# A change to a kernel

A Trainium2 kernel in raw Bass. Each change is traced through the code before it is run; then its result is given, and at the end why.

## The inputs

From the reference program:

~~~python
D_MODEL = 2048
BATCH = 1
SEQ = 256
DEPTH = 1
D_MIX = D_MODEL
CONV_WIDTH = D_MIX // 4
CONV_GROUPS = 4
CONV_GROUP_DIM = CONV_WIDTH // CONV_GROUPS
CONV_K = 3
ATTN_HEAD_DIM = 64
ATTN_HEADS = (D_MIX // 4) // ATTN_HEAD_DIM
ATTN_KV_HEADS = 2
ATTN_WIDTH = ATTN_HEADS * ATTN_HEAD_DIM
ATTN_KV_WIDTH = ATTN_KV_HEADS * ATTN_HEAD_DIM
WINDOW = 128
ATTN_BLOCK = 128
GDN_HEAD_DIM = 128
GDN_WIDTH = D_MIX - CONV_WIDTH - ATTN_WIDTH
GDN_HEADS = GDN_WIDTH // GDN_HEAD_DIM
GDN_CONV_K = 4
GDN_CHUNK = 64
D_FF = 4 * D_MODEL
EPS = 1e-6
IN_SPLITS = (CONV_WIDTH, CONV_WIDTH, CONV_WIDTH,
             ATTN_WIDTH, ATTN_KV_WIDTH, ATTN_KV_WIDTH,
             GDN_WIDTH, GDN_WIDTH, GDN_WIDTH, GDN_WIDTH,
             GDN_HEADS, GDN_HEADS)
D_IN = sum(IN_SPLITS)
kernel_name = "hybrid_parallel_heads_conv_swa_gdn"
_drawn_inputs = setup_inputs
def setup_inputs(seed: int = 0) -> dict:
    key = jax.random.key(seed)
    ks = jax.random.split(key, 18)
    f32 = jnp.float32
    def nrm(k, shape, scale):
        return jax.random.normal(k, shape, f32) * scale
    def gain(k, shape):
        return 1.0 + 0.05 * jax.random.normal(k, shape, f32)
    dt = jnp.exp(jax.random.uniform(ks[12], (DEPTH, GDN_HEADS), f32, math.log(1e-3), math.log(1e-1)))
    return {
        "x": nrm(ks[0], (BATCH, SEQ, D_MODEL), 1.0),
        "norm1_g": gain(ks[1], (DEPTH, D_MODEL)),
        "w_in": nrm(ks[2], (DEPTH, D_MODEL, D_IN), D_MODEL ** -0.5),
        "conv_w": nrm(ks[3], (DEPTH, CONV_K, CONV_WIDTH), CONV_K ** -0.5),
        "conv_out_g": gain(ks[4], (DEPTH, CONV_WIDTH)),
        "q_norm_g": gain(ks[5], (DEPTH, ATTN_HEAD_DIM)),
        "k_norm_g": gain(ks[6], (DEPTH, ATTN_HEAD_DIM)),
        "attn_sinks": nrm(ks[7], (DEPTH, ATTN_HEADS), 1.0),
        "attn_out_g": gain(ks[8], (DEPTH, ATTN_WIDTH)),
        "gdn_conv_w": nrm(ks[9], (DEPTH, GDN_CONV_K, 3 * GDN_WIDTH), GDN_CONV_K ** -0.5),
        "gdn_A_log": jnp.log(jax.random.uniform(ks[10], (DEPTH, GDN_HEADS), f32, 1.0, 16.0)),
        "gdn_dt_bias": dt + jnp.log(-jnp.expm1(-dt)),
        "gdn_norm_g": gain(ks[11], (DEPTH, GDN_HEAD_DIM)),
        "w_out": nrm(ks[13], (DEPTH, D_MIX, D_MODEL), D_MIX ** -0.5),
        "norm2_g": gain(ks[14], (DEPTH, D_MODEL)),
        "w_up": nrm(ks[15], (DEPTH, D_MODEL, D_FF), D_MODEL ** -0.5),
        "w_down": nrm(ks[16], (DEPTH, D_FF, D_MODEL), D_FF ** -0.5),
    }
def setup_inputs(seed=0):
    import zlib
    import numpy as np
    out = dict(_drawn_inputs(seed))
    spreads = {}
    factors = {'conv_out_g': 2.78, 'attn_sinks': 64.0, 'attn_out_g': 2.87, 'gdn_norm_g': 2.981}
    for name, (base, spread) in spreads.items():
        noise = np.random.default_rng([zlib.crc32(name.encode()), seed]).standard_normal(out[name].shape)
        drawn = base * np.exp(spread * noise) if base else spread * noise
        out[name] = __import__('jax').numpy.asarray(drawn.astype(out[name].dtype))
    for name, factor in factors.items():
        out[name] = (out[name] * factor).astype(out[name].dtype)
    return out
~~~

## The kernel

This version passes the check below. Parts that the changes do not touch are left out, as marked.

~~~python
from contextlib import ExitStack
from math import log
import concourse.bass as bass
from concourse import mybir
F32 = mybir.dt.float32
F32R = mybir.dt.float32r
ALU = mybir.AluOpType
ACT = mybir.ActivationFunctionType
AX_X = mybir.AxisListType.X
P = 128
EPS = 1e-6
NEG = -1e30
LOWEST = -3e38
LN_EXP = "natural_log_exp_and_others"
SILU = "silu_and_others"
def build(nc, x, norm1_g, w_in, conv_w, conv_out_g, q_norm_g, k_norm_g, attn_sinks, attn_out_g,
          gdn_conv_w, gdn_A_log, gdn_dt_bias, gdn_norm_g, w_out, norm2_g, w_up, w_down, out):
    S, D = x.shape[1], x.shape[2]
    FF = w_up.shape[2]
    MT = S // P
    KT = D // P
    NB = 512
    CT = NB // P
    KPC = 2
    CPB = KT // KPC
    RING = 4
    AHEAD = 3
    assert S == 256 and D == 2048 and FF % NB == 0 and MT == 2
    CONV_W = D // 4
    HA, DA = attn_sinks.shape[1], q_norm_g.shape[1]
    KV = 2
    HG, DG = gdn_A_log.shape[1], gdn_norm_g.shape[1]
    GDN_W = HG * DG
    assert DG == P and 2 * DA == P and HG == 8 and HA == 8 and CONV_W == NB and HA * DA == NB
    AT_Q = 3 * CONV_W
    AT_K = AT_Q + HA * DA
    KVW = 2 * KV * DA
    GD_Q = AT_K + KVW
    GD_K, GD_V, GD_Z = GD_Q + GDN_W, GD_Q + 2 * GDN_W, GD_Q + 3 * GDN_W
    GD_B = GD_Q + 4 * GDN_W
    BA = 2 * HG
    BLOCKS = [("kv", AT_K), ("aq", AT_Q),
# ... lines 43 to 46 left out
    NBLK = len(BLOCKS)
    AT_KV, AT_AQ, AT_CC, AT_CX, AT_CB, AT_Z = 0, 1, 8, 9, 10, 11
    QUADS = [1, 0, 2, 3]
    CPG = CT // KPC
    NCB = D // NB
    C_OUT = NBLK * CPB
    C_MLP = C_OUT + len(QUADS) * NCB * CPG
    C_LAST_QUAD = C_MLP - NCB * CPG
    FB = FF // NB
    C_LOOP = C_MLP + CPB
    PER = CPB + NCB * CPG
    TURNS = FB - 1
    C_LAST = C_LOOP + PER * TURNS
    CHUNKS = C_LAST + NCB * CPG
    G_MLP = len(QUADS) * NCB
    assert PER % RING == 0 and C_LOOP % RING == 0
    A_KV = CPB + 1
    A_Q = 2 * CPB
    A_HEADS = A_Q + 3
    A_STEPS = 8
    A_NORM = A_HEADS + KV * A_STEPS
    GDN_START = [5 * CPB + 6, 5 * CPB + 6 + 28]
    SILU_AT = [5 * CPB + 2, 8 * CPB + 2]
    LEVELS = 7
    HP = P // 2
    def after(b):
        return CPB * (b + 1)
    with ExitStack() as ctx:
        def sb(name, shape, dt=F32):
            return ctx.enter_context(nc.sbuf_tensor(name, shape, dt))
        def sem(name):
            return ctx.enter_context(nc.semaphore(name))
# ... lines 79 to 84 left out
        mix_hi = sb("mix_hi", [P, KT, S], F32R)
        mix_lo = sb("mix_lo", [P, KT, S], F32R)
        qkv = [[sb(f"gdn_{n}{b}", [P, CT, S]) for n in "kqv"] for b in range(2)]
        tok = sb("tok", [P, MT, NB])
        fm_a = sb("fm_a", [P, CT, S])
# ... lines 90 to 121 left out
        main = ctx.enter_context(nc.psum_tensor("main", [P, 2, MT, NB], F32))
        side = ctx.enter_context(nc.psum_tensor("side", [P, 4, NB], F32))
        N1, N2, CW, CO, AO, GN, QG, KG = KT + 23, 0, KT, KT + 12, KT + 16, KT + 20, KT + 21, KT + 22
        NROWS_B = KG + 1
        GC_TILES = 3 * GDN_W // P
        raw_loaded = [sem(f"raw_loaded{i}") for i in range(RING)]
        hi_ready, lo_ready, chunk_done = sem("hi_ready"), sem("lo_ready"), sem("chunk_done")
# ... lines 129 to 136 left out
        h_turned, h_hi_ready, h_lo_ready = (sem(n) for n in ("h_turned", "h_hi_ready", "h_lo_ready"))
# ... lines 138 to 149 left out
        z_silu, z_prod = sem("z_silu"), sem("z_prod")
# ... lines 151 to 161 left out
        hid_relu, hid_turned, hid_sq, hid_hi, hid_lo = (sem(n) for n in (
            "hid_relu", "hid_turned", "hid_sq", "hid_hi", "hid_lo"))
# ... lines 164 to 169 left out
        def flat(t):
            return t.rearrange("p a b -> p (a b)")
        def pair_ps(i):
            return main[:, i].rearrange("p m n -> p (m n)")
        def side_ps(i):
            return side[:, 2 * i:2 * i + 2].rearrange("p m n -> p (m n)")
        def tiles(t, n):
            return t.rearrange("p (a b) -> p a b", a=n)
        def over(t, n):
            return t.unsqueeze(1).to_broadcast([P, n, t.shape[1]])
        def along(t, w):
            return t.unsqueeze(2).to_broadcast([P, t.shape[1], w])
        att_k = buf[1][:, 0:NB]
        vals = tiles(buf[1][:, NB:NB + MT * KV * DA], MT)
        p1 = tiles(buf[2][:], 4)
        p0 = tiles(half[0][:], 4)
        def turn_ps(which, j):
            if which == 0:
                return (side_ps(0), pair_ps(1), side_ps(1), side_ps(0))[j]
            return side_ps(1)
        def block_ps(b):
            return side_ps(0) if b == NBLK - 1 else pair_ps(b % 2)
        def tap(b, k, t):
            first = {"gq": 0, "gk": HG, "gv": 2 * HG}[BLOCKS[b][0]]
            return k * GC_TILES + first + CT * ((b - 2) // 3) + t
        def raw_value(c):
            return 16 * (c // RING + 1) + 16 * min(c // RING + 1, CPB // RING)
        block = ctx.enter_context(nc.Block())
        @block.sync
        def _(sp):
            def load(c, slot, src):
                if c is not None:
                    sp.wait_ge(lo_ready, c)
                sp.dma_start(raw[:, slot], src).then_inc(raw_loaded[slot], 16)
            for c in range(C_OUT):
                b, k = c // CPB, c % CPB
                kind, col = BLOCKS[b]
                rows = slice(KPC * k, KPC * (k + 1))
                if c < NCB:
                    sp.dma_start(x_sb[:, :, c * NB:(c + 1) * NB],
                                 x_dram[:, :, c * NB:(c + 1) * NB]).then_inc(x_loaded[c], 16)
                free = c - RING + 1 if c >= RING else None
                if kind == "kv":
                    if free is not None:
                        sp.wait_ge(lo_ready, free)
                    sp.dma_start(raw[:, c % RING, :, 0:KVW],
                                 win_v[:, rows, col:col + KVW]).then_inc(raw_loaded[c % RING], 16)
                    sp.dma_start(raw[:, c % RING, :, KVW:KVW + BA],
                                 win_v[:, rows, GD_B:GD_B + BA]).then_inc(raw_loaded[c % RING], 16)
                else:
                    load(free, c % RING, win_v[:, rows, col:col + NB])
# ... lines 221 to 241 left out
            for n in range(NCB):
                sp.wait_ge(group_added, G_MLP + NCB * (FB - 1) + n + 1)
                sp.dma_start(out_dram[:, :, n * NB:(n + 1) * NB],
                             x_sb[:, :, n * NB:(n + 1) * NB]).then_inc(out_stored, 16)
            sp.wait_ge(out_stored, 16 * NCB)
        N_CONST = 16 + 3 * (LEVELS - 1)
        @block.gpsimd
        def _(pool):
            steps = [0]
            def step(ins):
                steps[0] += 1
                ins.then_inc(const_step, 1)
                pool.wait_ge(const_step, steps[0])
            def where(t, base, pattern, mult, fill, op=ALU.is_ge):
                step(pool.affine_select(out=t, in_=t, compare_op=op, fill=fill, base=base,
                                        pattern=pattern, channel_multiplier=mult))
# ... lines 258 to 292 left out
            for b in range(2):
# ... lines 294 to 302 left out
                pool.tensor_tensor(tiles(buf[0][:], units), tiles(buf[0][:], units),
                                   along(flat(gcum[:, h]), P), ALU.subtract).then_inc(gdn_rm2, 1)
                pool.wait_ge(gdn_AT, b + 1)
                pool.tensor_tensor(tiles(buf[1][:], units), tiles(buf[4], units),
                                   over(level[:, 0], units), ALU.mult).then_inc(gdn_tmp, 1)
                pool.wait_ge(gdn_tmp, b + 1)
                pool.tensor_tensor(tiles(buf[7], units), over(ident[:], units),
                                   tiles(buf[1][:], units), ALU.subtract).then_inc(gdn_MT0, 1)
                for l in range(1, LEVELS - 1):
                    if l == 1:
# ... lines 313 to 320 left out
        def _(act):
            def hi(loaded, slot, n=NB, used=None):
                act.wait_ge(raw_loaded[slot], loaded)
                if used is not None:
                    act.wait_ge(chunk_done, used)
                act.activation(w_hi[:, slot, :, 0:n], raw[:, slot, :, 0:n], ACT.Copy).then_inc(hi_ready, 1)
            def hi_of(c):
                if c < CHUNKS:
                    hi(raw_value(c), c % RING, KVW + BA if c < CPB else NB, c - RING + 1 if c >= RING else None)
            def inverse_root(ps, tmp, scale, waited, value, ln_sem, out_sem, bias=0.0):
                act.wait_ge(waited, value)
                act.activation(tmp, ps, ACT.Ln, scale=scale, bias=eps_col[:, 0:1]).then_inc(ln_sem, 1)
                act.wait_ge(ln_sem, value)
                act.activation(tmp, tmp, ACT.Exp, scale=-0.5, bias=bias).then_inc(out_sem, 1)
            def square(which, n):
                q = which * NCB + n
                if which == 0:
                    act.wait_ge(x_loaded[n], 16)
                else:
                    act.wait_ge(group_added, G_MLP - NCB + n + 1)
                if q > 0:
                    act.wait_ge(ss_act, q)
                act.activation(fm_a[:, 0:2].rearrange("p a b -> p (a b)"), x_sb[:, 0, n * NB:(n + 1) * NB],
                               ACT.Square, accum_out=ss[:, 0, n:n + 1]).then_inc(ss_act, 1)
            def scale_of_tokens(which):
                act.wait_ge(ssum_ready, which + 1)
                act.activation(rstd[:], ssum[:], ACT.Ln, scale=1.0 / D, bias=eps_col[:, 0:1]).then_inc(rstd_ln, 1)
                act.wait_ge(rstd_ln, which + 1)
                act.activation(rstd[:], rstd[:], ACT.Exp, scale=-0.5).then_inc(rstd_ready, 1)
            def piece(which, j):
                act.wait_ge(h_turned, which * NCB + j + 1)
                ps = turn_ps(which, j)
                for t in range(CT):
                    k = CT * j + t
                    g = (N2 if which else N1) + k
                    last = act.activation(h_hi[:, k], ps[:, t * S:(t + 1) * S], ACT.Copy, scale=cols_b[:, g:g + 1])
                last.then_inc(h_hi_ready, 1)
            def mixed(order, first, src, gain, waited, value):
                act.wait_ge(waited, value)
                if gain is None:
                    act.activation(mix_hi[:, first:first + CT], src[:], ACT.Copy).then_inc(mix_hi_ready, 1)
                    return
                for t in range(CT):
                    last = act.activation(mix_hi[:, first + t], src[:, t], ACT.Copy,
                                          scale=cols_b[:, gain + t:gain + t + 1])
                last.then_inc(mix_hi_ready, 1)
            def copy_block(b):
                act.wait_ge(chunk_done, after(b))
                if b == 0:
                    act.wait_ge(rstd_ready, 1)
                for m in range(MT):
                    ps, scale = main[:, b % 2, m], rstd[:, m:m + 1]
                    if b == AT_KV:
                        keys = ps[:, 0:KV * DA].rearrange("p (k d) -> p k d", d=DA)
# ... lines 375 to 377 left out
                        act.activation(vals[:, m], ps[:, KV * DA:KVW], ACT.Copy, scale=scale)
                        last = act.activation(ba[:, m], ps[:, KVW:KVW + BA], ACT.Copy, scale=scale)
                    else:
                        last = act.activation(tok[:, m], ps, ACT.Copy, scale=scale)
                last.then_inc(blk_copied, 1)
            def side_work(c):
                for b in range(NBLK):
                    if c == after(b):
                        copy_block(b)
                for n in range(NCB):
                    if c == C_LAST_QUAD + CPG * n + CPG - 1:
                        square(1, n)
                    if c == C_LAST_QUAD + CPG * n + CPG + 2:
                        piece(1, n)
                if c == C_MLP + 3:
                    scale_of_tokens(1)
                if c == A_KV + 1:
                    act.wait_ge(blk_turned, 1)
                    act.activation(buf[4][:, 0:NB], pair_ps(0)[:, 0:NB], ACT.Square).then_inc(att_sq, 1)
                if c == A_KV + 2:
                    inverse_root(side[:, 0], buf[4][:, 0:NB], 1.0 / DA, att_sum, 1, att_ln, att_rs)
                if c == A_KV + 3:
                    act.wait_ge(gate_dve, 3)
                    act.activation(sc[3][:], sc[0][:], ACT.Exp)
                    act.activation(sc[4][:], sc[2][:], ACT.Exp)
# ... lines 403 to 460 left out
                if c == after(AT_CC) + 1:
                    act.wait_ge(blk_turned, AT_CC + 1)
                    act.activation(flat(fm_a[:]), pair_ps(AT_CC % 2), ACT.Copy).then_inc(cm_a, 1)
                if c == after(AT_CX) + 2:
                    act.wait_ge(cm_prod, 1)
# ... lines 466 to 480 left out
                for i in range(2):
                    b = AT_Z + i
                    if c == after(b) + 1:
                        act.wait_ge(blk_turned, b + 1)
                        if i == 1:
                            act.wait_ge(mix_lo_ready, 3)
                        act.activation(flat(fm_a[:]), block_ps(b), ACT.Silu).then_inc(z_silu, 1)
                    if c == after(b) - (3, 2)[i]:
                        act.preload_act_table_set(SILU)
# ... lines 490 to 493 left out
                if c == GDN_START[1] + 26:
                    act.wait_ge(gdn_o1ps, 2)
                    act.wait_ge(gdn_r1, 2)
                    act.dma_start(x_sb[:], x_dram).then_inc(x_back, 16)
            def gdn(i, s):
                k_t, q_t, v_t = qkv[i]
                if s == 0:
                    act.wait_ge(silu_done, 3 * (i + 1))
                    if i:
                        act.wait_ge(gdn_on, i)
                    act.activation(buf[2][:], flat(k_t[:]), ACT.Square).then_inc(gdn_sq, 1)
                    act.activation(buf[3][:], flat(q_t[:]), ACT.Square).then_inc(gdn_sq, 1)
                if s == 1:
                    inverse_root(side_ps(0), buf[2][:], 1.0, gdn_sum, 2 * i + 1, gdn_ln, gdn_rs)
                if s == 2:
                    inverse_root(side_ps(1), buf[3][:], 1.0, gdn_sum, 2 * i + 2, gdn_ln, gdn_rs, bias=q_scale[:, 0:1])
                if s == 3:
                    act.wait_ge(gdn_grow, i + 1)
                    act.activation(tiles(half[0][:], CT),
                                   side_ps(0).rearrange("p (h m t) -> p h m t", h=CT, m=MT)[:, :, 1],
                                   ACT.Exp).then_inc(gdn_eg, 1)
                if s == 5:
                    act.wait_ge(gdn_rm2, i + 1)
                    act.activation(buf[0][:], buf[0][:], ACT.Exp).then_inc(gdn_dec, 1)
                if s == 9:
                    act.wait_ge(gdn_Mps, i + 1)
                    act.wait_ge(gdn_kbe, 2 * i + 2)
                    act.activation(buf[3][:], side_ps(0), ACT.Copy).then_inc(gdn_M0, 1)
                for l in range(1, LEVELS):
                    if s == 8 + 2 * l:
                        if l > 1:
                            act.wait_ge(gdn_MTps, 5 * i + l - 1)
                            act.activation(buf[7], side_ps(1), ACT.Copy).then_inc(gdn_MT, 1)
                        act.wait_ge(gdn_Y, 6 * i + l)
                        if l < LEVELS - 1:
                            act.activation(buf[2][:], side_ps(0), ACT.Copy).then_inc(gdn_Ysb, 1)
                        else:
                            act.activation(buf[2][HP:P, 0:NB], side[HP:P, 0], ACT.Copy).then_inc(gdn_Ysb, 1)
                if s == 22:
                    act.wait_ge(gdn_v0ps, i + 1)
                    act.activation(half[4][:], side[:, 0], ACT.Copy).then_inc(gdn_v0, 1)
                if s == 25:
                    act.wait_ge(gdn_v1ps, i + 1)
                    act.activation(half[4][:], side[:, 0], ACT.Copy).then_inc(gdn_v1, 1)
                if s == 26:
                    act.wait_ge(gdn_o1ps, i + 1)
                    act.activation(q_t[:, :, P:S], tiles(side[:, 1], CT), ACT.Copy).then_inc(gdn_o1, 1)
                    act.wait_ge(gdn_o1, i + 1)
                    act.wait_ge(gdn_o0, i + 1)
                    act.activation(buf[2][:], flat(q_t[:]), ACT.Square).then_inc(gdn_osq, 1)
                if s == 27:
                    inverse_root(side_ps(1), buf[2][:], 1.0 / DG, gdn_osum, i + 1, gdn_oln, gdn_ors)
            act.dma_start(rows_n, norm1_g.rearrange("o (t n) -> (o t) n", n=P)).then_inc(norm1_loaded, 16)
            act.preload_act_table_set(LN_EXP)
            hi_of(0)
            act.wait_ge(cols_ready, 1)
            for j in range(NCB):
                piece(0, j)
                if 0 < j < AHEAD:
                    hi_of(j)
            act.wait_ge(const_step, 3)
            for c in range(C_LOOP):
                hi_of(c + AHEAD)
                if c < NCB:
                    square(0, c)
                if c == NCB + 1:
                    scale_of_tokens(0)
                side_work(c)
            def relu(value):
                act.wait_ge(chunk_done, value)
                for m in range(MT):
                    last = act.activation(tok[:, m], side[:, m], ACT.Relu, scale=rstd[:, m:m + 1])
                last.then_inc(hid_relu, 1)
            def square_hidden(value):
                act.wait_ge(hid_turned, value)
                act.activation(flat(fm_a[:]), side_ps(1), ACT.Square).then_inc(hid_sq, 1)
            def hidden_hi(value):
                act.wait_ge(hid_sq, value)
                act.activation(mix_hi[:, 0:CT], fm_a[:], ACT.Copy).then_inc(hid_hi, 1)
            relu(C_LOOP)
            square_hidden(1)
            with act.Fori(0, TURNS) as it:
                for s in range(PER):
                    c = C_LOOP + s + AHEAD
                    hi(it * (16 * PER // RING) + raw_value(c), c % RING, NB, it * PER + (c - RING + 1))
                    if s == 0:
                        hidden_hi(it + 1)
                    if s == CPB:
                        relu(it * PER + (C_LOOP + CPB))
                    if s == CPB + 4:
                        act.wait_ge(hid_lo, it + 1)
                        square_hidden(it + 2)
            act.wait_ge(chunk_done, C_LAST)
            act.wait_ge(hid_sq, FB)
            for j in range(2):
                act.activation(mix_hi[:, KPC * j:KPC * (j + 1)], fm_a[:, KPC * j:KPC * (j + 1)],
                               ACT.Copy).then_inc(hid_hi, 1)
            for c in range(C_LAST, CHUNKS):
                hi_of(c + AHEAD)
        @block.vector
        def _(dve):
            def lo(ready, slot, n=NB):
                dve.wait_ge(hi_ready, ready)
                dve.tensor_tensor(w_lo[:, slot, :, 0:n], raw[:, slot, :, 0:n],
                                  w_hi[:, slot, :, 0:n].bitcast(F32), ALU.subtract).then_inc(lo_ready, 1)
            def lo_of(c):
                if c < CHUNKS:
                    lo(c + 1, c % RING, KVW + BA if c < CPB else NB)
            def square(which, n):
                q = which * NCB + n
                if which == 0:
                    dve.wait_ge(x_loaded[n], 16)
                else:
                    dve.wait_ge(group_added, G_MLP - NCB + n + 1)
                if q > 0:
                    dve.wait_ge(ss_dve, q)
                cols = x_sb[:, 1, n * NB:(n + 1) * NB]
                dve.tensor_tensor_reduce(fm_a[:, 2:4].rearrange("p a b -> p (a b)"), cols, cols, 1.0, 0.0,
                                         ALU.mult, ALU.add, ss[:, 1, n:n + 1]).then_inc(ss_dve, 1)
            def sum_of_squares(which):
                dve.wait_ge(ss_act, NCB * (which + 1))
                dve.wait_ge(ss_dve, NCB * (which + 1))
                dve.tensor_reduce(ssum[:], ss[:], AX_X, ALU.add).then_inc(ssum_ready, 1)
            def piece(which, j):
                dve.wait_ge(h_hi_ready, which * NCB + j + 1)
                ps = turn_ps(which, j)
                for t in range(CT):
                    k = CT * j + t
                    g = (N2 if which else N1) + k
                    last = dve.scalar_tensor_tensor(h_lo[:, k], ps[:, t * S:(t + 1) * S], cols_b[:, g:g + 1],
                                                    h_hi[:, k].bitcast(F32), ALU.mult, ALU.subtract)
                last.then_inc(h_lo_ready, 1)
            def mixed(order, first, src, gain):
                dve.wait_ge(mix_hi_ready, order + 1)
                if gain is None:
                    dve.tensor_tensor(mix_lo[:, first:first + CT], src[:],
                                      mix_hi[:, first:first + CT].bitcast(F32), ALU.subtract).then_inc(mix_lo_ready, 1)
                    return
                for t in range(CT):
                    last = dve.scalar_tensor_tensor(mix_lo[:, first + t], src[:, t], cols_b[:, gain + t:gain + t + 1],
                                                    mix_hi[:, first + t].bitcast(F32), ALU.mult, ALU.subtract)
                last.then_inc(mix_lo_ready, 1)
            def add_group(done, pair, n):
                dve.wait_ge(chunk_done, done)
                cols = x_sb[:, :, n * NB:(n + 1) * NB]
                dve.tensor_tensor(cols, main[:, pair], cols, ALU.add).then_inc(group_added, 1)
            def add_group_of(c):
                g = (c - C_OUT) // CPG
                add_group(c + 1, (g + 1) % 2, g % NCB)
            gates = [0]
            def gate_op(ins):
                gates[0] += 1
                ins.then_inc(gate_dve, 1)
                dve.wait_ge(gate_dve, gates[0])
            def side_work(c):
                if C_OUT <= c < C_MLP and c % CPG == CPG - 1:
                    if c == C_OUT + CPG - 1:
                        dve.wait_ge(x_back, 16)
                    add_group_of(c)
                for n in range(NCB):
                    if c == C_LAST_QUAD + CPG * n + CPG - 1:
                        square(1, n)
                    if c == C_LAST_QUAD + CPG * n + CPG + 2:
                        piece(1, n)
                if c == C_MLP + 2:
                    sum_of_squares(1)
                if c == 3:
                    dve.wait_ge(cols_turned, 3)
                    dve.tensor_copy(cols_b[:, 0:NROWS_B], side[:, 3, 0:NROWS_B]).then_inc(cols_ready, 1)
                    dve.tensor_copy(cols_a[:], side[:, 3, P:P + 96]).then_inc(cols_ready, 1)
                if c == A_KV + 2:
                    dve.wait_ge(att_rs, 1)
                    dve.scalar_tensor_tensor(att_k, pair_ps(0)[:, 0:NB], cols_b[:, KG:KG + 1], buf[4][:, 0:NB],
                                             ALU.mult, ALU.mult).then_inc(att_qk, 1)
                    dve.wait_ge(att_qk, 1)
# ... lines 669 to 731 left out
                        dve.reciprocal(rden[:], dsum[:]).then_inc(att_den, 1)
                        dve.wait_ge(att_den, 2 * kv + 2)
                        dve.tensor_tensor(p1, p1, along(rden[:, 0:4], S), ALU.mult)
                        dve.tensor_tensor(p0, p0, along(rden[:, 4:8], P), ALU.mult).then_inc(att_p, 1)
                    if c == a + 6:
                        dve.wait_ge(att_pT, kv + 1)
                        dve.tensor_copy(half[1][:], side[:, 2]).then_inc(att_pT0, 1)
                if c == A_NORM + 1:
                    dve.wait_ge(att_rs, 3)
                    dve.tensor_tensor(flat(fm_b[:]), flat(fm_b[:]), buf[4], ALU.mult).then_inc(att_on, 1)
                if c == A_NORM + 2:
                    mixed(0, CT, fm_b, AO)
                for b in range(2, 8):
                    j = c - after(b)
                    if 1 <= j <= 3:
                        if j == 1:
                            dve.wait_ge(conv_first, b - 1)
                        else:
                            dve.wait_ge(conv_step, 3 * (b - 2) + j - 1)
                        dst = qkv[(b - 2) // 3][(b - 2) % 3]
                        for t in range(CT):
                            w = tap(b, 3 - j, t)
                            last = dve.scalar_tensor_tensor(dst[:, t, j:S], pair_ps(b % 2)[:, t * S:(t + 1) * S - j],
                                                            cols_a[:, w:w + 1], dst[:, t, j:S], ALU.mult, ALU.add)
                        last.then_inc(conv_step, 1)
                        if j == 3:
                            dve.wait_ge(conv_step, 3 * (b - 1))
                            dve.engine_nop().then_inc(pair_free, 1)
                for i in range(2):
                    gdn(i, c - GDN_START[i])
                if c == after(AT_CX) + 1:
                    dve.wait_ge(blk_turned, AT_CX + 1)
                    dve.wait_ge(cm_a, 1)
                    dve.tensor_tensor(flat(fm_a[:]), pair_ps(AT_CX % 2), flat(fm_a[:]), ALU.mult).then_inc(cm_prod, 1)
                    dve.wait_ge(cm_prod, 1)
                    dve.engine_nop().then_inc(pair_free, 1)
                for j in (1, 2):
                    if c == after(AT_CX) + 1 + j:
                        if j == 1:
                            dve.wait_ge(cm_first, 1)
                        else:
                            dve.wait_ge(cm_step, 1)
                        for t in range(CT):
                            w = CW + (2 - j) * CT + t
                            last = dve.scalar_tensor_tensor(fm_b[:, t, j:S], fm_a[:, t, 0:S - j], cols_b[:, w:w + 1],
                                                            fm_b[:, t, j:S], ALU.mult, ALU.add)
                        last.then_inc(cm_step, 1)
                if c == after(AT_CC) + 1:
                    dve.wait_ge(cm_a, 1)
                    dve.engine_nop().then_inc(pair_free, 1)
                if c == after(AT_CB) + 1:
                    dve.wait_ge(blk_turned, AT_CB + 1)
                    dve.wait_ge(cm_step, 2)
                    dve.tensor_tensor(flat(fm_b[:]), pair_ps(AT_CB % 2), flat(fm_b[:]), ALU.mult).then_inc(cm_out, 1)
                if c == after(AT_CB) + 4:
                    dve.wait_ge(cm_rs, 1)
                    dve.engine_nop().then_inc(pair_free, 1)
                    dve.tensor_tensor(flat(fm_b[:]), flat(fm_b[:]), flat(tok[:]), ALU.mult).then_inc(cm_on, 1)
                if c == after(AT_CB) + 5:
                    mixed(1, 0, fm_b, CO)
                for i in range(2):
                    b = AT_Z + i
                    if b == NBLK - 1 and c == after(b) + 1:
                        dve.wait_ge(blk_copied, NBLK)
                        dve.engine_nop().then_inc(pair_free, 1)
                    if c == after(b) + 2:
                        dve.wait_ge(z_silu, i + 1)
                        if b < NBLK - 1:
                            dve.engine_nop().then_inc(pair_free, 1)
                        dve.wait_ge(gdn_on, i + 1)
                        dve.tensor_tensor(flat(fm_a[:]), flat(fm_a[:]), flat(qkv[i][1][:]), ALU.mult).then_inc(z_prod, 1)
                    if c == after(b) + 3:
                        mixed(2 + i, 2 * CT + CT * i, fm_a, None)
            def gdn(i, s):
                k_t, q_t, v_t = qkv[i]
                units = 2 * CT
                h = slice(4 * i, 4 * i + 4)
                if s == 2:
                    dve.wait_ge(gdn_rs, 2 * i + 1)
                    dve.tensor_tensor(flat(k_t[:]), flat(k_t[:]), buf[2][:], ALU.mult).then_inc(gdn_kn, 1)
                if s == 3:
# ... lines 813 to 815 left out
                    if i == 0:
                        dve.wait_ge(att_scores, KV)
                    else:
                        dve.wait_ge(gdn_Y, 6 * i)
                    dve.tensor_tensor(tiles(buf[0][:], units), tiles(side_ps(0), units), over(upper_add[:], units),
# ... lines 821 to 848 left out
                for l in range(1, LEVELS):
                    if s == 9 + 2 * l:
                        dve.wait_ge(gdn_upd, 6 * i + l)
                        if l < LEVELS - 1:
                            if l == 1:
                                dve.wait_ge(gdn_M0, i + 1)
                            dve.tensor_tensor(buf[3][:], buf[3][:], side_ps(1), ALU.subtract).then_inc(gdn_M, 1)
                        else:
                            dve.tensor_scalar(tiles(buf[7], units)[0:HP, :, HP:P], tiles(side[:, 2], units)[0:HP],
                                              -1.0, None, ALU.mult).then_inc(gdn_MTlast, 1)
# ... lines 859 to 862 left out
                if s == 24:
                    dve.wait_ge(gdn_kSps, i + 1)
                    vb = buf[6].rearrange("p (h m t) -> p h m t", h=CT, m=MT)[:, :, 1]
                    dve.tensor_tensor(tiles(half[0][:], CT), vb, tiles(side[:, 3], CT), ALU.subtract).then_inc(gdn_r1, 1)
                if s == 27:
                    dve.wait_ge(gdn_ors, i + 1)
                    dve.scalar_tensor_tensor(flat(q_t[:]), flat(q_t[:]), cols_b[:, GN:GN + 1], buf[2][:],
                                             ALU.mult, ALU.mult).then_inc(gdn_on, 1)
            dve.wait_ge(cols_turned, 1)
            dve.tensor_copy(cols_b[:, N1:N1 + KT], main[:, 0, 0, 0:KT]).then_inc(cols_ready, 1)
            lo_of(0)
            for j in range(NCB):
                piece(0, j)
                if 0 < j < AHEAD:
                    lo_of(j)
            for c in range(C_LOOP):
                lo_of(c + AHEAD)
                if c < NCB:
                    square(0, c)
                if c == NCB:
                    sum_of_squares(0)
                side_work(c)
            def hidden_lo(value):
                dve.wait_ge(hid_hi, value)
                dve.tensor_tensor(mix_lo[:, 0:CT], fm_a[:], mix_hi[:, 0:CT].bitcast(F32),
                                  ALU.subtract).then_inc(hid_lo, 1)
            with dve.Fori(0, TURNS) as it:
                for s in range(PER):
                    lo(it * PER + (C_LOOP + s + AHEAD + 1), (s + AHEAD) % RING)
                    if s == 0:
                        hidden_lo(it + 1)
                    if s >= CPB and (s - CPB) % CPG == CPG - 1:
                        n = (s - CPB) // CPG
                        add_group(it * PER + (C_LOOP + s + 1), (G_MLP + n + 1) % 2, n)
            for j in range(2):
                half_tiles = slice(KPC * j, KPC * (j + 1))
                dve.wait_ge(hid_hi, FB + j)
                dve.tensor_tensor(mix_lo[:, half_tiles], fm_a[:, half_tiles],
                                  mix_hi[:, half_tiles].bitcast(F32), ALU.subtract).then_inc(hid_lo, 1)
            for c in range(C_LAST, CHUNKS):
                lo_of(c + AHEAD)
                if (c - C_LAST) % CPG == CPG - 1:
                    n = (c - C_LAST) // CPG
                    add_group(c + 1, (G_MLP + n + 1) % 2, n)
        @block.tensor
        def _(pe):
            def chunk(ready, slot, lhs, k, banks, n, first, last):
                hi_t, lo_t = lhs
                pe.wait_ge(lo_ready, ready)
                for j in range(KPC):
                    for m in range(MT):
                        a_hi = hi_t[:, k + j, m * P:(m + 1) * P]
                        a_lo = lo_t[:, k + j, m * P:(m + 1) * P]
                        w_h, w_l = w_hi[:, slot, j, 0:n], w_lo[:, slot, j, 0:n]
                        o = banks[:, m, 0:n]
                        end = last and j == KPC - 1
                        pe.matmul(o, a_hi, w_h, start=first and j == 0, stop=False)
                        pe.matmul(o, a_hi, w_l, start=False, stop=False)
                        ins = pe.matmul(o, a_lo, w_h, start=False, stop=end)
                ins.then_inc(chunk_done, 1)
            h_t, mix_t = (h_hi, h_lo), (mix_hi, mix_lo)
            def turn_piece(which, j):
                if which == 0:
                    pe.wait_ge(x_loaded[j], 16)
                    if j == 3:
                        pe.wait_ge(h_lo_ready, 1)
                else:
                    pe.wait_ge(group_added, G_MLP - NCB + j + 1)
                    if j > 0:
                        pe.wait_ge(h_lo_ready, NCB + j)
                ps = turn_ps(which, j)
                for t in range(CT):
                    for m in range(MT):
                        ins = pe.transpose(ps[:, t * S + m * P:t * S + (m + 1) * P],
                                           x_sb[:, m, (CT * j + t) * P:(CT * j + t + 1) * P], ident[:])
                ins.then_inc(h_turned, 1)
            def turn_block(b):
                pe.wait_ge(blk_copied, b + 1)
                if b == NBLK - 1:
                    pe.wait_ge(gdn_o1, 2)
                ps = block_ps(b)
                if b == AT_KV:
                    for k in range(KV):
                        for m in range(MT):
                            ins = pe.transpose(ps[:, k * S + m * P:k * S + (m + 1) * P],
                                               tok[:, m, k * P:(k + 1) * P], ident[:])
                else:
                    for t in range(CT):
                        for m in range(MT):
                            ins = pe.transpose(ps[:, t * S + m * P:t * S + (m + 1) * P],
                                               tok[:, m, t * P:(t + 1) * P], ident[:])
                ins.then_inc(blk_turned, 1)
            def sums(ps, weights, src, n=2):
                for j in range(n):
                    ins = pe.matmul(ps[:, j * NB:(j + 1) * NB], weights[:], src[:, j * NB:(j + 1) * NB],
                                    start=True, stop=True)
                return ins
            def side_work(c):
                for b in range(NBLK):
                    if c == (A_KV if b == AT_KV else after(b)):
                        turn_block(b)
                for n in range(NCB):
                    if c == C_LAST_QUAD + CPG * n + CPG + 1:
                        turn_piece(1, n)
                if c == 2:
                    pe.wait_ge(h_lo_ready, 3)
                    pe.wait_ge(rows_loaded, 16 * 9)
                    pe.transpose(side[:, 3, 0:NROWS_B], rows_b[0:NROWS_B, :],
                                 ident[0:NROWS_B, 0:NROWS_B]).then_inc(cols_turned, 1)
                    pe.wait_ge(convw_loaded, 16)
                    pe.transpose(side[:, 3, P:P + 96], rows_a, ident[0:96, 0:96]).then_inc(cols_turned, 1)
                if c == A_KV + 1:
                    pe.wait_ge(att_sq, 1)
                    pe.wait_ge(const_step, N_CONST)
                    sums(side[:, 0], pair_ones, buf[4], 1).then_inc(att_sum, 1)
# ... lines 978 to 1029 left out
                if c == after(AT_CB) + 2:
                    pe.wait_ge(cm_sq, 1)
                    sums(pair_ps(AT_CB % 2), ones, flat(tok[:])).then_inc(cm_sum, 1)
            def gdn(i, s):
                k_t, q_t, v_t = qkv[i]
                units = [(h, m) for h in range(CT) for m in range(MT)]
                def unit(t, h, m):
                    return t[:, (2 * h + m) * P:(2 * h + m + 1) * P]
                def head(t, h):
                    return t[:, h * P:(h + 1) * P]
                def column(t, h, m):
                    return t[:, 4 * i + h, m:m + 1].to_broadcast([P, P])
# ... lines 1042 to 1158 left out
            pe.wait_ge(norm1_loaded, 16)
            pe.transpose(main[:, 0, 0, 0:KT], rows_n, ident[0:KT, 0:KT]).then_inc(cols_turned, 1)
            for j in range(NCB):
                turn_piece(0, j)
            pe.wait_ge(cols_ready, 1)
            for c in range(C_OUT):
# ... lines 1165 to 1167 left out
                if b == 0:
                    pe.wait_ge(h_lo_ready, k * KPC // CT + 1)
                n = KVW + BA if b == AT_KV else NB
                chunk(c + 1, c % RING, h_t, k * KPC, main[:, b % 2], n, k == 0, k == CPB - 1)
                side_work(c)
            for c in range(C_OUT, C_MLP):
                g, k = (c - C_OUT) // CPG, (c - C_OUT) % CPG
                if k == 0:
                    if g < 2:
                        pe.wait_ge(pair_free, NBLK - 1 + g)
                    else:
                        pe.wait_ge(group_added, g - 1)
                    if g % NCB == 0:
                        pe.wait_ge(mix_lo_ready, g // NCB + 1)
                chunk(c + 1, c % RING, mix_t, QUADS[g // NCB] * CT + k * KPC, main[:, (g + 1) % 2], NB,
                      k == 0, k == CPG - 1)
                side_work(c)
            def turn_hidden(value):
                pe.wait_ge(hid_relu, value)
                for t in range(CT):
                    for m in range(MT):
                        ins = pe.transpose(side_ps(1)[:, t * S + m * P:t * S + (m + 1) * P],
                                           tok[:, m, t * P:(t + 1) * P], ident[:])
                ins.then_inc(hid_turned, 1)
            for k in range(CPB):
                pe.wait_ge(h_lo_ready, NCB + k * KPC // CT + 1)
                chunk(C_MLP + k + 1, (C_MLP + k) % RING, h_t, k * KPC, side[:, 0:2], NB, k == 0, k == CPB - 1)
                side_work(C_MLP + k)
            turn_hidden(1)
            with pe.Fori(0, TURNS) as it:
                pe.wait_ge(hid_relu, it + 1)
                for s in range(CPB):
                    chunk(it * PER + (C_LOOP + s + 1), s % RING, h_t, s * KPC, side[:, 0:2], NB,
                          s == 0, s == CPB - 1)
                pe.wait_ge(hid_lo, it + 1)
                for s in range(CPB, PER):
                    n, k = (s - CPB) // CPG, (s - CPB) % CPG
                    if k == 0:
                        pe.wait_ge(group_added, it * NCB + (G_MLP + n - 1))
                    chunk(it * PER + (C_LOOP + s + 1), s % RING, mix_t, k * KPC, main[:, (G_MLP + n + 1) % 2], NB,
                          k == 0, k == CPG - 1)
                    if s == CPB + 2:
                        turn_hidden(it + 2)
            for c in range(C_LAST, CHUNKS):
                n, k = (c - C_LAST) // CPG, (c - C_LAST) % CPG
                if n == 0:
                    pe.wait_ge(hid_lo, FB + k)
                if k == 0:
                    pe.wait_ge(group_added, G_MLP + NCB * (FB - 1) + n - 1)
                chunk(c + 1, c % RING, mix_t, k * KPC, main[:, (G_MLP + n + 1) % 2], NB, k == 0, k == CPG - 1)
_INS = ["x", "norm1_g", "w_in", "conv_w", "conv_out_g", "q_norm_g", "k_norm_g", "attn_sinks", "attn_out_g",
        "gdn_conv_w", "gdn_A_log", "gdn_dt_bias", "gdn_norm_g", "w_out", "norm2_g", "w_up", "w_down"]
def kernel(**inputs):
    import numpy as np
    import concourse.bacc as bacc
    from concourse.bass_utils import run_bass_kernel_spmd
    nc = bacc.Bacc("TRN2", target_bir_lowering=False, num_devices=1)
    arrays, args = {}, []
    for name in _INS:
        a = np.ascontiguousarray(inputs[name])
        arrays[f"in_{name}"] = a
        args.append(nc.dram_tensor(f"in_{name}", a.shape, mybir.dt.from_np(a.dtype), kind="ExternalInput").ap())
    args.append(nc.dram_tensor("out_0", inputs["x"].shape, F32, kind="ExternalOutput").ap())
    build(nc, *args)
    r = run_bass_kernel_spmd(nc, [arrays], core_ids=[0])
    return r.results[0]["out_0"]
~~~

## The check

Each version is built for the chip and then run in the instruction-level simulator with its race detector on. The run must end, and the outputs must be finite and agree with the reference within bounds. A version can fail by a data race, a semaphore race, a deadlock, NaN or inf, wrong values, a read of memory that it has not written, or a refusal by the build. The simulator fills memory that was never written with NaN and refuses most reads of bytes that still belong to an earlier tile. The race detector takes semaphore waits and drains, with what follows from them, as order. Queue order serves between TensorE's matmuls and transposes, except in the row-tile case below; on another engine it does not order a compute instruction's write after an earlier compute instruction's read, whatever the distance. It also counts as data races, when nothing orders them, two engines on one PSUM bank and 32-partition quadrant, reads included; two matmuls from different row tiles of one tiling mode into one bank and quadrant; and two Pool instructions in which different Q7 cores both read or both write the same 16 partitions, the cores being counted from each operand's start partition. A wait on an engine's compute instruction covers its earlier compute instructions. Most reads of SBUF or PSUM bytes last written under another tensor's name are refused, padding included.

## Change 1, to the kernel above

~~~diff
--- before.py
+++ after.py
@@ -186,7 +186,9 @@
         def turn_ps(which, j):
             if which == 0:
                 return (side_ps(0), pair_ps(1), side_ps(1), side_ps(0))[j]
-            return side_ps(1)
+            return (side_ps(1), side_ps(0), side_ps(1), side_ps(1))[j]
+        def turn_slot(n):
+            return C_LAST_QUAD + CPG * n + CPG + (1 if n < NCB - 1 else 2)
         def block_ps(b):
             return side_ps(0) if b == NBLK - 1 else pair_ps(b % 2)
         def tap(b, k, t):
@@ -387,7 +389,7 @@
                 for n in range(NCB):
                     if c == C_LAST_QUAD + CPG * n + CPG - 1:
                         square(1, n)
-                    if c == C_LAST_QUAD + CPG * n + CPG + 2:
+                    if c == turn_slot(n) + 1:
                         piece(1, n)
                 if c == C_MLP + 3:
                     scale_of_tokens(1)
@@ -553,12 +555,15 @@
                     hi_of(j)
             act.wait_ge(const_step, 3)
             for c in range(C_LOOP):
-                hi_of(c + AHEAD)
+                if c < CPB or c >= C_OUT:
+                    hi_of(c + AHEAD)
                 if c < NCB:
                     square(0, c)
                 if c == NCB + 1:
                     scale_of_tokens(0)
                 side_work(c)
+                if CPB <= c < C_OUT:
+                    hi_of(c + AHEAD)
             def relu(value):
                 act.wait_ge(chunk_done, value)
                 for m in range(MT):
@@ -583,10 +588,9 @@
                     if s == CPB + 4:
                         act.wait_ge(hid_lo, it + 1)
                         square_hidden(it + 2)
-            act.wait_ge(chunk_done, C_LAST)
             act.wait_ge(hid_sq, FB)
             for j in range(2):
-                act.activation(mix_hi[:, KPC * j:KPC * (j + 1)], fm_a[:, KPC * j:KPC * (j + 1)],
+                act.activation(mix_hi[:, CT + KPC * j:CT + KPC * (j + 1)], fm_a[:, KPC * j:KPC * (j + 1)],
                                ACT.Copy).then_inc(hid_hi, 1)
             for c in range(C_LAST, CHUNKS):
                 hi_of(c + AHEAD)
@@ -653,7 +657,7 @@
                 for n in range(NCB):
                     if c == C_LAST_QUAD + CPG * n + CPG - 1:
                         square(1, n)
-                    if c == C_LAST_QUAD + CPG * n + CPG + 2:
+                    if c == turn_slot(n) + 1:
                         piece(1, n)
                 if c == C_MLP + 2:
                     sum_of_squares(1)
@@ -741,6 +745,8 @@
                     dve.tensor_tensor(flat(fm_b[:]), flat(fm_b[:]), buf[4], ALU.mult).then_inc(att_on, 1)
                 if c == A_NORM + 2:
                     mixed(0, CT, fm_b, AO)
+                for i in range(2):
+                    gdn(i, c - GDN_START[i])
                 for b in range(2, 8):
                     j = c - after(b)
                     if 1 <= j <= 3:
@@ -757,8 +763,6 @@
                         if j == 3:
                             dve.wait_ge(conv_step, 3 * (b - 1))
                             dve.engine_nop().then_inc(pair_free, 1)
-                for i in range(2):
-                    gdn(i, c - GDN_START[i])
                 if c == after(AT_CX) + 1:
                     dve.wait_ge(blk_turned, AT_CX + 1)
                     dve.wait_ge(cm_a, 1)
@@ -791,7 +795,7 @@
                     mixed(1, 0, fm_b, CO)
                 for i in range(2):
                     b = AT_Z + i
-                    if b == NBLK - 1 and c == after(b) + 1:
+                    if b == NBLK - 1 and c == after(b):
                         dve.wait_ge(blk_copied, NBLK)
                         dve.engine_nop().then_inc(pair_free, 1)
                     if c == after(b) + 2:
@@ -876,12 +880,15 @@
                 if 0 < j < AHEAD:
                     lo_of(j)
             for c in range(C_LOOP):
-                lo_of(c + AHEAD)
+                if c < CPB or c >= C_OUT:
+                    lo_of(c + AHEAD)
                 if c < NCB:
                     square(0, c)
                 if c == NCB:
                     sum_of_squares(0)
                 side_work(c)
+                if CPB <= c < C_OUT:
+                    lo_of(c + AHEAD)
             def hidden_lo(value):
                 dve.wait_ge(hid_hi, value)
                 dve.tensor_tensor(mix_lo[:, 0:CT], fm_a[:], mix_hi[:, 0:CT].bitcast(F32),
@@ -895,10 +902,10 @@
                         n = (s - CPB) // CPG
                         add_group(it * PER + (C_LOOP + s + 1), (G_MLP + n + 1) % 2, n)
             for j in range(2):
-                half_tiles = slice(KPC * j, KPC * (j + 1))
+                last_tiles = slice(CT + KPC * j, CT + KPC * (j + 1))
                 dve.wait_ge(hid_hi, FB + j)
-                dve.tensor_tensor(mix_lo[:, half_tiles], fm_a[:, half_tiles],
-                                  mix_hi[:, half_tiles].bitcast(F32), ALU.subtract).then_inc(hid_lo, 1)
+                dve.tensor_tensor(mix_lo[:, last_tiles], fm_a[:, KPC * j:KPC * (j + 1)],
+                                  mix_hi[:, last_tiles].bitcast(F32), ALU.subtract).then_inc(hid_lo, 1)
             for c in range(C_LAST, CHUNKS):
                 lo_of(c + AHEAD)
                 if (c - C_LAST) % CPG == CPG - 1:
@@ -928,8 +935,10 @@
                         pe.wait_ge(h_lo_ready, 1)
                 else:
                     pe.wait_ge(group_added, G_MLP - NCB + j + 1)
-                    if j > 0:
-                        pe.wait_ge(h_lo_ready, NCB + j)
+                    if j == 1:
+                        pe.wait_ge(z_silu, 2)
+                    if j > 1:
+                        pe.wait_ge(h_lo_ready, NCB + j - (j == 2))
                 ps = turn_ps(which, j)
                 for t in range(CT):
                     for m in range(MT):
@@ -962,7 +971,7 @@
                     if c == (A_KV if b == AT_KV else after(b)):
                         turn_block(b)
                 for n in range(NCB):
-                    if c == C_LAST_QUAD + CPG * n + CPG + 1:
+                    if c == turn_slot(n):
                         turn_piece(1, n)
                 if c == 2:
                     pe.wait_ge(h_lo_ready, 3)
@@ -1190,7 +1199,7 @@
                                            tok[:, m, t * P:(t + 1) * P], ident[:])
                 ins.then_inc(hid_turned, 1)
             for k in range(CPB):
-                pe.wait_ge(h_lo_ready, NCB + k * KPC // CT + 1)
+                pe.wait_ge(h_lo_ready, NCB + max(k * KPC // CT + 1, 2))
                 chunk(C_MLP + k + 1, (C_MLP + k) % RING, h_t, k * KPC, side[:, 0:2], NB, k == 0, k == CPB - 1)
                 side_work(C_MLP + k)
             turn_hidden(1)
@@ -1214,7 +1223,7 @@
                     pe.wait_ge(hid_lo, FB + k)
                 if k == 0:
                     pe.wait_ge(group_added, G_MLP + NCB * (FB - 1) + n - 1)
-                chunk(c + 1, c % RING, mix_t, k * KPC, main[:, (G_MLP + n + 1) % 2], NB, k == 0, k == CPG - 1)
+                chunk(c + 1, c % RING, mix_t, CT + k * KPC, main[:, (G_MLP + n + 1) % 2], NB, k == 0, k == CPG - 1)
 _INS = ["x", "norm1_g", "w_in", "conv_w", "conv_out_g", "q_norm_g", "k_norm_g", "attn_sinks", "attn_out_g",
         "gdn_conv_w", "gdn_A_log", "gdn_dt_bias", "gdn_norm_g", "w_out", "norm2_g", "w_up", "w_down"]
 def kernel(**inputs):
~~~

### Trace

1. Hunks in order.
- `turn_ps`: second-norm pieces use side banks 2-3, 0-1, 2-3, 2-3. New `turn_slot`.
- ACT `piece(1, n)` moves to `turn_slot(n) + 1`.
- ACT `hi_of(c + AHEAD)` follows `side_work(c)` for 8 <= c < 104.
- ACT tail: the `chunk_done` wait is dropped and `mix_hi` tiles 4-7 replace 0-3.
- DVE `piece` slots move. `gdn` goes ahead of the conv taps. `pair_free` of block 12 moves to c == after(12). `lo_of` moves like `hi_of`, and the tail `mix_lo` tiles move.
- PE: waits in `turn_piece`, turn slots, the `h_lo_ready` wait of the MLP chunks, and tail chunks on tiles 4-7.

2. Constants: CPB 8, CPG 2, NCB 4, NBLK 13, C_OUT 104, C_LAST_QUAD 128, C_MLP 136, C_LOOP 144, FB 16, PER 16, TURNS 15, C_LAST 384, G_MLP 16. `turn_slot` gives 131, 133, 135, 138, and the pieces run at 132, 134, 136, 139. `turn_slot` sits in the scope of `build` ahead of all blocks, so every engine body sees it.

3. Does `turn_piece(1, 1)` overwrite banks 0-1 while they are still read? The last tenant is `turn_block(12)`, since `block_ps(12)` is `side_ps(0)`. Its reader is ACT's `activation(flat(fm_a[:]), block_ps(b), ACT.Silu).then_inc(z_silu, 1)` at c = 105, the second `z_silu` increment. PE has `pe.wait_ge(z_silu, 2)`. Older readers such as `gdn_v1` precede `gdn_o1`, on which `turn_block(12)` waited for 2. The removed wait on `h_lo_ready` 5 protected banks 2-3, which piece 1 no longer uses.

4. Turn 2 (c = 135) writes banks 2-3, last read by piece 0. The wait is `NCB + j - (j == 2)` = 5, which DVE posts at the end of piece 0; DVE had waited on `h_hi_ready`, so ACT's read is inside it. Turn 3 (c = 138) waits for 7, the end of piece 2. Both match the bank's previous tenant. Pieces 1 and 2 can be in flight together, but in different banks. Within a piece, DVE starts after ACT's increment, so the two never share a bank unordered.

5. MLP chunk 136 writes `side[:, 0:2]`, where piece 1 now lies. Its wait is NCB + max(1, 2) = 6, the end of piece 1 on DVE. For k = 4 the wait is 7, and for k = 6 (c = 142) it is 8. Turn 3 is issued after chunk 138, four chunks before its value is demanded, in banks 2-3 while the accumulation runs in 0-1. By the Trainium skill's PSUM page, `first_mm` clears bits only in the bank it writes, so the transposes do not disturb the open groups. `turn_hidden(1)` reuses banks 2-3 after chunk 143, past the wait for 8.

6. Can that stretch lock? DVE at c = 136 does `lo_of(139)`, then piece 2, which needs ACT's piece 2 and the turn at 135. That turn needs `group_added` 15 (DVE c = 133) and `h_lo_ready` 5 (DVE c = 132). Turn 3 needs `group_added` 16, from DVE c = 135. ACT at 139 waits `h_turned` 8, posted after chunk 138, whose low half came from DVE iteration 135. `scale_of_tokens(1)` at 139 follows the piece and needs DVE's sum at 138. Every arrow points backwards.

7. Moved `hi_of` and `lo_of`: c = 7 issues chunk 10 before side work, c = 8 issues 11 after it, c = 103 issues 106 after, and c = 104 issues 107 before. No chunk is skipped or repeated, so `hi_ready` and `lo_ready` counts hold. A hang now needs side work of c on ACT or DVE to wait for PE work of c + 3. Printed waits reach back: `copy_block(b)` at after(b) wants chunk c - 1, and `blk_turned` uses at after(b) + 1 want PE c - 1. The KV steps 10, 11 and 12 want work of the same c or earlier. `gdn` waits pair same-numbered or earlier steps where printed.

8. Does the move lose implied order? DVE side work c now follows `hi_ready` c + 3, and ACT posts that after its own side work c - 1: the same coverage as before. Coverage of PE drops from side work c - 2 to c - 3. Places that could feel it: `tok` in `copy_block` has an explicit `chunk_done` wait; `buf[2]` for Ysb waits `gdn_Y`; `half[4]` waits `gdn_v1ps`; the `q_t` write waits `gdn_o1ps` and `gdn_o0`; `buf[3]` waits `gdn_M0`, or `gdn_upd`. These waits come from PE and cover its earlier reads. Parts of `gdn` and `side_work` are left out and cannot be judged.

9. `gdn` before the taps: taps run at c = 17 + 8(b - 1)... corrected: at after(b) + 1 to + 3, so b = 5, 6, 7 give 49-51, 57-59, 65-67, steps 3-5, 11-13, 19-21 of `gdn(0)`. Those taps write `qkv[1]`, while `gdn(0)` uses `qkv[0]`; b = 4 ends at 43, before 46. A cycle would need ACT to wait on a same-slot tap before work `gdn` wants. Step 21 at c = 67 wants `gdn_upd` 6, fed by ACT's step 20 at c = 66, a slot earlier. `pair_free` of b posts at after(b) + 3 against a need at after(b) + 8.

10. `pair_free` for block 12 at c = 104: DVE waits `blk_copied` 13, which ACT posts at c = 104 after `chunk_done` 104; neither needs DVE's later work. Block 11 posts at 98, so the order of increments is unchanged. Group 0 waits 12, group 1 (chunk 106, pair 0) waits 13, after ACT has read pair 0.

11. Tail without `chunk_done` 384: ACT writes `mix_hi` 4-7. Loop chunks read tiles 0-3 only, through `k * KPC` with k below 2. Tiles 4-7 were last read by quad `QUADS[0]` = 1, chunks 104-111, far behind ACT's earlier `chunk_done` waits. DVE inherits that through `hid_hi`. Counts: the loop gives `hid_hi` 15, then 16 and 17, matching FB + j; `hid_lo` gives 16 and 17, matching FB + k. `hid_sq` reaches 1 + 15 = 16. Reads at `CT + k * KPC` cover 4-5 and 6-7, the tiles written. `fm_a` slices 0-1 and 2-3 stay matched on both engines, with no later writer.

12. Weighing: no printed line shows a fault. The riskiest new access is piece 1 in banks 0-1, between the Silu read and the MLP accumulation; `pe.wait_ge(z_silu, 2)` closes the front and `max(k * KPC // CT + 1, 2)` the back. The residual risk is a race or hang in left-out side work, from the one-slot weaker PE coverage. The forecast is a pass.

Verdict before the run: it passes the check (chance of passing: 85 in 100).

### Result

The version passed the check.

## Why change 1 passed

A near version failed with a data race:

~~~text
PsumBankConflict: PSUM bank conflict (core 0): PE WRITE(side) and the earlier Activation READ(side) both use PSUM bank 4, partitions 0-31, and nothing orders them: the earlier instruction is Activation instruction #341 and engine PE is only synchronized with Activation instructions through #337.
Prior Instruction I-1402 : ACT Activation out=[dt.float32r@h_hi_set+1280:[[4096, 128], [1, 256]]] in=[dt.float32@side_set+256:[[2048, 128], [1, 256]], 0, dt.float32@cols_b_set+5:[[56, 128], [1, 1]], 0] func=ActivationFunctionType.Copy 
[cut]
~~~

From that version to this one:

~~~diff
--- before.py
+++ after.py
@@ -936,4 +936,6 @@
                 else:
                     pe.wait_ge(group_added, G_MLP - NCB + j + 1)
+                    if j == 1:
+                        pe.wait_ge(z_silu, 2)
                     if j > 1:
                         pe.wait_ge(h_lo_ready, NCB + j - (j == 2))
@@ -1198,5 +1200,5 @@
                 ins.then_inc(hid_turned, 1)
             for k in range(CPB):
-                pe.wait_ge(h_lo_ready, NCB + k * KPC // CT + 1)
+                pe.wait_ge(h_lo_ready, NCB + max(k * KPC // CT + 1, 2))
                 chunk(C_MLP + k + 1, (C_MLP + k) % RING, h_t, k * KPC, side[:, 0:2], NB, k == 0, k == CPB - 1)
                 side_work(C_MLP + k)
~~~

The place most easily broken is `side[:, 0:2]`. `turn_ps` now puts second-norm piece 1 there, and `chunk` at `C_MLP` soon accumulates into the same banks.

The near version demanded only `NCB + 0 + 1` = 5 at k = 0, which is the end of piece 0. ACT's reads of piece 1 were left unordered with the first MLP matmuls. Its message fits: `h_hi_set+1280` is tile 5 (1280 / 256), `cols_b_set+5` is `N2` + 5, and `side_set+256` is t = 1. Together they are the second activation of piece 1, in the first bank of `side`. The PE writer is not named; it is likely the k = 0 chunk.

`NCB + max(k * KPC // CT + 1, 2)` demands 6. DVE posts that after piece 1, having itself waited for `h_hi_ready` 6, so both engines' reads are covered.

The deciding rule comes from the message and the check, and the PSUM page agrees: two engines on one bank and quadrant need an order, reads included. On a chip an overlap there would risk a collision error and wrong reads (not run).

The trace in hindsight. The forecast was right. Step 5 decided it, with 6 demanded at chunk 136; step 12 named that line as closing the back. Step 8 is wrong in two details. ACT's `q_t` write waits only `gdn_o1ps`; the wait on `gdn_o0` comes after that write, before the Square. Also, not all the waits it lists come from PE: `gdn_M0` is posted by ACT, though the same `buf[3]` write waits `gdn_upd` too. Neither detail changed the forecast. The front, which step 3 closes at the turn, has printed cover as well: DVE waits for `z_silu` 2 at c = 106 and posts `group_added` 14 only later, and the turn waits for 14. The pass settles, for the checker, the doubt in steps 8 and 12 about one slot less PE coverage, and the hang question of steps 7 and 9. Steps 7, 8 and 9 rested partly on left-out `gdn` and `side_work` lines.

To carry over. When a transposed piece moves to another PSUM bank pair, recompute the wait of the next accumulation into that pair: it must cover the last reader of the piece now there, even if its own operands need a smaller count.
